# A change to a kernel

A Trainium2 kernel in raw Bass. Each change is traced through the code before it is run; then its result is given, and at the end why.

## The inputs

From the reference program:

~~~python
D_MODEL = 1024
BATCH = 1
SEQ = 1024
DEPTH = 1
DEC_BATCH = 8
DEC_SEQ = 1
PAST_LEN = 2048
PAGE_SIZE = 128
HEADS_A = 16
KV_HEADS_A = 4
GROUP_A = HEADS_A // KV_HEADS_A
HEAD_DIM_A = D_MODEL // HEADS_A
WINDOW = 128
HEADS_B = 4
DK_B = D_MODEL // 2 // HEADS_B
DV_B = D_MODEL // HEADS_B
GATE_RANK = 16
GATE_TEMP = 16.0
GLA_CHUNK = 64
PEER_HEADS = 8
N_KEYS = 128
N_EXPERTS = N_KEYS * N_KEYS
PEER_TOPK = 16
PEER_DKEY = 256
PEER_DHALF = PEER_DKEY // 2
PEER_BLOCK = 256
EPS = 1e-6
COLS = (HEADS_A * HEAD_DIM_A, KV_HEADS_A * HEAD_DIM_A, KV_HEADS_A * HEAD_DIM_A,
        HEADS_B * DK_B, HEADS_B * DK_B, HEADS_B * DV_B, HEADS_B * DV_B,
        GATE_RANK, D_MODEL, D_MODEL)
IN_COLS = sum(COLS)
kernel_name = "hybrid_swa_gla_peer_step"
_drawn_inputs = setup_inputs
def setup_inputs(seed: int = 0) -> dict:
    key = jax.random.key(seed)
    ks = jax.random.split(key, 20)
    f32 = jnp.float32
    nrm = lambda k, shape, scale: jax.random.normal(k, shape, f32) * scale
    return {
        "x_prompt": nrm(ks[0], (BATCH, SEQ, D_MODEL), 1.0),
        "x_sample": nrm(ks[1], (DEC_BATCH, DEC_SEQ, D_MODEL), 1.0),
        "cache_k_win": nrm(ks[2], (DEPTH, DEC_BATCH, WINDOW, KV_HEADS_A, HEAD_DIM_A), 1.0),
        "cache_v_win": nrm(ks[3], (DEPTH, DEC_BATCH, WINDOW, KV_HEADS_A, HEAD_DIM_A), 1.0),
        "state_gla": nrm(ks[4], (DEPTH, DEC_BATCH, HEADS_B, DK_B, DV_B), 1.0),
        "norm1_g": 1.0 + nrm(ks[5], (DEPTH, D_MODEL), 0.05),
        "w_in": nrm(ks[6], (DEPTH, D_MODEL, IN_COLS), D_MODEL ** -0.5),
        "w_gla_gate": nrm(ks[7], (DEPTH, GATE_RANK, HEADS_B * DK_B), GATE_RANK ** -0.5),
        "b_gla_gate": nrm(ks[8], (DEPTH, HEADS_B * DK_B), 0.1),
        "attn_sinks": nrm(ks[9], (DEPTH, HEADS_A), 0.5),
        "gla_norm_g": 1.0 + nrm(ks[10], (DEPTH, DV_B), 0.05),
        "w_out": nrm(ks[11], (DEPTH, D_MODEL, D_MODEL), D_MODEL ** -0.5),
        "norm2_g": 1.0 + nrm(ks[12], (DEPTH, D_MODEL), 0.05),
        "peer_wq": nrm(ks[13], (DEPTH, D_MODEL, PEER_HEADS * PEER_DKEY), D_MODEL ** -0.5),
        "peer_subkeys": nrm(ks[14], (DEPTH, PEER_HEADS, 2, N_KEYS, PEER_DHALF), PEER_DHALF ** -0.5),
        "peer_u": nrm(ks[15], (DEPTH, N_EXPERTS, D_MODEL), D_MODEL ** -0.5),
        "peer_v": nrm(ks[16], (DEPTH, N_EXPERTS, D_MODEL), 0.5),
        "final_norm_g": 1.0 + nrm(ks[17], (D_MODEL,), 0.05),
    }
def setup_inputs(seed=0):
    import zlib
    import numpy as np
    out = dict(_drawn_inputs(seed))
    spreads = {}
    factors = {}
    for name, (base, spread) in spreads.items():
        noise = np.random.default_rng([zlib.crc32(name.encode()), seed]).standard_normal(out[name].shape)
        drawn = base * np.exp(spread * noise) if base else spread * noise
        out[name] = __import__('jax').numpy.asarray(drawn.astype(out[name].dtype))
    for name, factor in factors.items():
        out[name] = (out[name] * factor).astype(out[name].dtype)
    return out
~~~

## The kernel

This version passes the check below. Parts that the changes do not touch are left out, as marked.

~~~python
# ... lines 1 to 3 stand in the diff
from contextlib import ExitStack
P = 128
D = 1024
KC = D // P
SEQ = 1024
NS = 8
TILES = SEQ // P
CHUNKS = 2
TC = TILES // CHUNKS
CT = TC * P
ST = TC
HA, KVH, HD, W = 16, 4, 64, 128
HB, DK, DV = 4, 128, 256
RANK = 16
GATE_TEMP = 16.0
EPS = 1e-6
PH, NK, TOPK = 8, 128, 16
NE = NK * NK
PAIRS = PH * TOPK
HC = 2 * PH
UC = 256
# ... lines 25 to 32 left out
SLOTS = 16
GROUPS = PAIRS // SLOTS
USES = TC * GROUPS + TC * 2 * GROUPS
ROUTE_GAPS = TC * 9 + TC + 1
# ... lines 37 to 44 stand in the diff
C_IOTA = C_MASK + 8 * 128
C_DIST_S = C_IOTA + 16
C_SLOPE_S = C_DIST_S + 128
# ... lines 48 to 66 left out
class Signal:
    def __init__(self, sem, keys):
        self.sem, self.keys, self.n = sem, {k: i + 1 for i, k in enumerate(keys)}, 0
    def at(self, key):
        return self.keys[key]
    def did(self, key):
        self.n += 1
        assert self.keys[key] == self.n, (key, self.keys[key], self.n)
        return 1
def tiles_of(c):
    return [(t, P) for t in range(TC)] + ([(ST, NS)] if c == 0 else [])
def pair_jobs(c):
    return [(0, 2, P), (2, 2, P)] + ([(ST, 1, NS)] if c == 0 else [])
def psum_jobs():
    jobs = []
    for c in range(CHUNKS):
# ... lines 83 to 103 left out
        if c == 0:
            jobs.append((("gateS",), "dve"))
        for n in range(2 * HB):
# ... lines 107 to 117 stand in the diff
                jobs += [(("vB", b, g), "dve") for g in range(2)]
        for kind, eng in (("rb", "dve"), ("gb", "act")):
            for u in range(4):
                jobs += tm(kind, u, eng)
        for t, _ in tiles_of(c):
            jobs += [(("uT", c, t, g), "act") for g in range(2)]
        for u in range(4):
# ... lines 125 to 132 stand in the diff
def sample_accumulations():
    return [("fmS",), ("ogS",), ("qS",)]
def build(nc, a, o):
# ... lines 136 to 139 left out
    with ctx:
        def sb(name, shape, dt=fp32):
            return ctx.enter_context(nc.sbuf_tensor(name, shape, dt))
        def sem(name):
            return ctx.enter_context(nc.semaphore(name))
# ... lines 145 to 147 left out
        arena = sb("arena", [P, 25 * 256])
        kaT = sb("kaT", [P, 2, P + CT])
        va = sb("va", [P, 1 + TC, KVH * HD])
        qbT = sb("qbT", [P, HB, CT])
        kbT = sb("kbT", [P, HB, CT])
        bTb = sb("bTb", [P, HB * CT])
        wring = sb("wring", [P, WR, KC, UC])
        Pbb = sb("Pbb", [P, 2 * 4 * 256])
# ... lines 156 to 161 stand in the diff
        picks = sb("picks", [P, 2, TILES, PAIRS])
        early_dots = sb("early_dots", [P, TC * PAIRS])
        gateS = sb("gateS", [NS, PAIRS])
        eidS = sb("eidS", [NS, PAIRS])
# ... lines 166 to 172 left out
        nTs = sb("nTs", [P, KC, NS])
# ... lines 174 to 197 left out
        ident = cst[:, C_ID:C_ID + P]
# ... lines 199 to 205 left out
        oa = big[:, 5 * D:10 * D].rearrange("p (t d) -> p t d", t=5)
        vog = big[:, 10 * D:15 * D].rearrange("p (t d) -> p t d", t=5)
        s0 = [big[:, 15 * D:16 * D].rearrange("p (h d) -> p h d", h=HB),
              Pbb[:, 0:D].rearrange("p (h d) -> p h d", h=HB)]
        nT = nTb[:, :].rearrange("p (k t) -> p k t", k=KC)
        qaT = arena[:, 0:8 * CT].rearrange("p (b t) -> p b t", b=8)
# ... lines 212 to 218 stand in the diff
        qh = arena[:, 5 * D:5 * D + 2 * CT].rearrange("p (n t) -> p n t", n=2)
        tmp = arena[:, 0:CT].rearrange("p (t n) -> p t n", t=TC)
        bT = bTb[:, :].rearrange("p (h t) -> p h t", h=HB)
        kTs = bTb[:, :].rearrange("p (q b s) -> p q b s", q=2, b=NS)
        keysT = bTb[:, :].rearrange("p (q n) -> p q n", q=HC)
# ... lines 224 to 226 left out
        sig = Pbb[:, D:2 * D].rearrange("p (n i c) -> p n i c", n=2, i=2)
# ... lines 228 to 235 left out
        bank = [ctx.enter_context(nc.psum_tensor(f"bank{i}", [P, 512], fp32)) for i in range(8)]
        RING = 6
        jobs = psum_jobs()
        full = Signal(sem("full"), [k for k, _ in jobs])
# ... lines 240 to 242 left out
        acc_full = Signal(sem("acc_full"), [("fmS",), ("qS",)])
        acc_free = Signal(sem("acc_free"), sample_accumulations())
        def B(key):
            return bank[number[key] % RING]
        def room(pe, key):
            n = number[key] - RING
            if n >= 0:
                before = jobs[n][0]
                pe.wait_ge(evac[owner[before]].sem, evac[owner[before]].at(before))
            return B(key)
        def emptied(eng, key):
            eng.wait_ge(evac[owner[key]].sem, evac[owner[key]].at(key))
# ... lines 255 to 257 left out
        CC = range(CHUNKS)
# ... lines 259 to 282 left out
        NG = 2 * HB
        gk = [(c, n) for c in CC for n in range(NG)]
        d_ready = Signal(sem("d_ready"), gk)
        e_ready = Signal(sem("e_ready"), gk)
        q_ready = Signal(sem("q_ready"), gk)
        k_ready = Signal(sem("k_ready"), gk)
        sc_ready = Signal(sem("sc_ready"), [(c, n, j) for c, n in gk for j in range(2)])
        s0a = Signal(sem("s0a"), range(NS))
        s0n = Signal(sem("s0n"), range(NS))
        ogb = Signal(sem("ogb"), range(NS))
        fmz = sem("fmz")
        knew = sem("knew")
        gates_k = [(k, c, u, p[0]) for c in CC for k in ("ga", "rb", "gb") for u in range(4) for p in pair_jobs(c)]
        sig_ready = Signal(sem("sig_ready"), gates_k)
# ... lines 297 to 303 stand in the diff
        n2_ready = Signal(sem("n2_ready"), both)
        n2_all = Signal(sem("n2_all"), [*CC])
        qS_ready = sem("qS_ready")
        sv_ready = Signal(sem("sv_ready"), [*CC])
        ex_ready = Signal(sem("ex_ready"), [*CC])
        picked = Signal(sem("picked"), both)
        routed = Signal(sem("routed"), [*CC])
        outs = Signal(sem("outs"), ["kSn", "kwin", "state"])
        gate_used = {k: i for i, k in enumerate(gates_k)}
# ... lines 313 to 317 left out
        ring = [big[:, r * D:(r + 1) * D] for r in range(SLOTS)]
        n2t, ht = nTb[:, 0:D], nTb[:, D:2 * D]
        acc = [nTb[:, 2 * D:3 * D], nTb[:, 3 * D:4 * D]]
        diag = [arena[:, k * P:(k + 1) * P] for k in range(SLOTS // 2)]
        gfb = arena[:, D:2 * D]
        dots, act_g, wgt = (arena[:, 2 * D + i * P:2 * D + (i + 1) * P] for i in range(3))
# ... lines 324 to 326 left out
        ix = sb("ix", [P, 2, SLOTS], u32)
        dg = sb("dg", [P, SLOTS])
        zero = arena[:, 2 * D + 3 * P:2 * D + 5 * P].bitcast(bf16)
        ixS = sb("ixS", [P, NS], u32)
        gT = sb("gT", [P, NS])
# ... lines 332 to 347 left out
        gathered = [sem(f"gathered{r}") for r in range(SLOTS)]
        slot_used = [sem(f"slot_used{r}") for r in range(SLOTS)]
        d_n2, d_h, d_gf, d_y = sem("d_n2"), sem("d_h"), sem("d_gf"), sem("d_y")
        n2_used, h_used = sem("n2_used"), sem("h_used")
        dots_ready, act_ready, wgt_ready = sem("dots_ready"), sem("act_ready"), sem("wgt_ready")
# ... lines 353 to 356 left out
        sx = {k: sem("sx_" + k) for k in ("T", "ix", "n2b", "dot", "gelu", "w", "v", "y", "rms", "out")}
# ... lines 358 to 361 left out
        def use(first, tile, phase, i, b):
            if first == 0:
                return tile * GROUPS + b + i * 2
            return tile * (2 * GROUPS) + (TC * GROUPS + phase * GROUPS + b) + i * 2
        def experts_pool(pool):
# ... lines 367 to 372 left out
            for first in (0, TC):
                if first:
                    pool.wait_ge(picked.sem, picked.at((CHUNKS - 1, TC - 1)))
                with pool.Fori(0, TC) as tile:
                    for phase in ((1,) if first == 0 else (0, 1)):
                        table = a["u"] if phase == 0 else a["v"]
                        with pool.Fori(0, GROUPS // 2) as i:
                            for b in range(2):
                                k = tile * PAIRS + i * (2 * SLOTS) + (first * PAIRS + b * SLOTS)
                                nc.gpsimd.tensor_copy(ix[:, b, :], eidx_f[:, bass.ds(k, SLOTS)]).then_inc(ix_ready, 1)
                                hold(pool, "pool", ix_ready, use(first, tile, phase, i, b) + 1)
                                for r in range(SLOTS):
                                    hold(pool, "pool", slot_used[r], use(first, tile, phase, i, b) + 1)
# ... lines 386 to 395 stand in the diff
                    .then_inc(gathered[r], 16)
            pool.wait_ge(d_out, 16 * N_OUT)
            for i in range(2):
                pool.wait_ge(d_st[i], 16 * (NS // 2))
        def experts_sp(sp):
            sp.wait_ge(evac["dve"].sem, evac["dve"].at(("s", CHUNKS - 1, HC - 1)))
# ... lines 402 to 422 left out
        def experts_dve(dve):
            v = nc.vector
            TT, STT = v.tensor_tensor, v.scalar_tensor_tensor
# ... lines 426 to 443 left out
            def sums(first, tile):
                dve.sem_inc(dots_ready, 1)
                v.memset(acc[0], 0.0)
                v.memset(acc[1], 0.0)
                dve.drain()
                dve.wait_ge(act_ready, tile + (first + 1))
# ... lines 450 to 463 stand in the diff
                dve.wait_ge(d_h, tile * 16 + (first * 16 + 16))
                TT(ysum, ysum, ht, ALU.add)
                dve.drain()
                dve.sem_inc(h_used, 1)
                dve.wait_ge(v_done, tile + (first + 1))
# ... lines 469 to 472 left out
                dve.sem_inc(y_sum, 1)
                dve.wait_ge(y_rms, tile + (first + 1))
                v.reciprocal(fs[:, 1:2], fs[:, 1:2])
                dve.drain()
                dve.wait_ge(y_free, tile + (first + 1))
                STT(yout, ysum, fs[:, 1:2], gfb, ALU.mult, ALU.mult).then_inc(y_out, 1)
# ... lines 479 to 496 stand in the diff
                    n = 2 * t + g
                    dve.wait_ge(sx["n2b"], n + 1)
                    x = ring[t][:, g * 512:(g + 1) * 512]
                    v.tensor_tensor_reduce(out=x, in0=x, in1=bank[1 + n % 4][:, :], scale=1.0, scalar=0.0, op0=ALU.mult, op1=ALU.add,
                                           accum_out=dS[:, t, g:g + 1]).then_inc(sx["dot"], 1)
# ... lines 502 to 521 left out
        def experts_act(act, route_exp):
            A = nc.scalar.activation
# ... lines 524 to 542 left out
            act.wait_ge(sx["dot"], 2 * NS + 1)
            A(aT[:, :], aT[:, :], ACT.Gelu).then_inc(sx["gelu"], 1)
            act.wait_ge(sx["y"], 1)
            A(ysq[0:NS, :], ysum[0:NS, :], ACT.Square, accum_out=fs[0:NS, 0:1])
            act.drain()
# ... lines 548 to 553 stand in the diff
                    pe.wait_ge(wgt_ready, tile + (first + 1))
                    for g in range(2):
                        mm(bank[6 + g][:, :], zero[:, 0:P], zero[:, :], start=True, stop=False)
                    with pe.Fori(0, GROUPS // 2) as i:
                        for b in range(2):
                            for k in range(SLOTS // 2):
# ... lines 560 to 562 left out
                                pe.wait_ge(gathered[r], use(first, tile, 1, i, b) * 16 + 16)
                                for g in range(2):
                                    last = mm(bank[6 + g][:, :], diag[k], ring[r][:, g * 512:(g + 1) * 512], start=False, stop=False)
                                last.then_inc(slot_used[r], 1)
# ... lines 567 to 574 stand in the diff
                    n = 2 * t + g
                    if n >= 4:
                        pe.wait_ge(sx["dot"], n - 3)
                    mm(bank[1 + n % 4][:, :], ident[0:NS, t:t + 1].broadcast_to((NS, P)), n2t[0:NS, g * 512:(g + 1) * 512],
                       start=True, stop=True).then_inc(sx["n2b"], 1)
# ... lines 580 to 589 left out
        def sample_attention_pe(pe):
            mm, tr = nc.tensor.matmul, nc.tensor.transpose
# ... lines 592 to 645 left out
        def sample_attention_dve(dve):
            v = nc.vector
            TT, TS, STT = v.tensor_tensor, v.tensor_scalar, v.scalar_tensor_tensor
# ... lines 649 to 695 left out
            dve.sem_inc(acc_free.sem, acc_free.did(("ogS",)))
        def route_tile(dve, c, t, R, gap=lambda: None):
# ... lines 698 to 795 left out
        def _(pool):
# ... lines 797 to 807 left out
            def ga_gate(c, u, p):
                p0, n, R = p
                key = ("ga", c, u, p0)
                pool.wait_ge(sig_ready.sem, sig_ready.at(key))
                x = oa[0:R, p0:p0 + n, u * UC:(u + 1) * UC]
                g.tensor_tensor(x, x, sig[0:R, gate_used[key] % 2, 0:n, :], ALU.mult).then_inc(sig_used.sem, sig_used.did(key))
            issued = [0]
            def early(to):
                while issued[0] < to:
                    e = issued[0]
                    t, k = e // PAIRS, e % PAIRS
                    if e == 0:
                        pool.wait_ge(d_scr[0], 64)
                        pool.wait_ge(d_st[0], 16 * (NS // 2))
                        pool.wait_ge(full.sem, full.at(("n2T", 0, ST, 1)))
                    if k == 0:
                        pool.wait_ge(picked.sem, picked.at((0, t)))
                    if k == ES:
                        pool.dma_start(n2e, o["n2"][t * P:(t + 1) * P, :].rearrange("p (a d) -> p a d", a=2)).then_inc(d_n2e, 16)
                    if e >= ES:
                        pool.wait_ge(early_used[e % ES], e // ES)
                    pool.indirect_dma_start(out=eslots[e % ES].rearrange("p a d -> p (a d)"), out_offset=None, in_=a["u"],
                                            in_offset=bass.IndirectOffsetOnAxis(ap=eidx[:, t, k:k + 1], axis=0))\
                        .then_inc(early_in[e % ES], 16)
                    issued[0] += 1
            def early_before(*point):
                early(min(early_at[point] + ES, TC * PAIRS))
            for c in CC:
# ... lines 836 to 844 left out
                for n in range(NG):
                    h, hf = n // 2, n % 2
                    if c:
                        early_before("gla", n, 0)
                    pool.wait_ge(e_ready.sem, e_ready.at((c, n)))
# ... lines 850 to 861 stand in the diff
                        if b == 0:
                            pool.wait_ge(sc_ready.sem, sc_ready.at((0, NG - 1, 1)))
# ... lines 864 to 879 left out
                    pool.wait_ge(outs.sem, outs.at("state"))
                    pool.dma_start(o["sp"].rearrange("h p d -> p h d"), state[:, :, :]).then_inc(d_out, 16)
                for u in range(4):
                    for p0, n, R in pair_jobs(c):
# ... lines 884 to 888 left out
                        g.tensor_tensor(x, x, sig[0:R, gate_used[key] % 2, 0:n, :], ALU.mult).then_inc(sig_used.sem, sig_used.did(key))
                        pool.wait_ge(sig_used.sem, sig_used.at(key))
                        gl = glag[0:R, :].rearrange("p (i d) -> p i d", i=1).broadcast_to((R, n, DV))
                        g.tensor_tensor(x, x, gl, ALU.mult).then_inc(gl_mul.sem, gl_mul.did(key))
                for u in range(4):
# ... lines 894 to 907 stand in the diff
                    early_before("n2", 0)
                pool.wait_ge(h_ready.sem, h_ready.at(c))
# ... lines 910 to 920 left out
        def _(pe):
            mm, tr = nc.tensor.matmul, nc.tensor.transpose
            def weights(c, kind, u):
                n = c * NU + UNITS.index((kind, u))
                pe.wait_ge(d_w[n % WR], 16 * (n // WR + 1))
                return wring[:, n % WR, :, :]
            def token_major(c, kind, u, p, lhs, lhs_s):
                p0, n, R = p
                w = wring[:, (c * NU + UNITS.index((kind, u))) % WR, :, :]
                key = (kind, c, u, p0)
                ps = room(pe, key)
                for i in range(n):
                    for k in range(KC):
                        x = lhs_s[:, k, :] if R == NS else lhs[:, k, (p0 + i) * P:(p0 + i + 1) * P]
                        last = mm(ps[0:R, i * UC:(i + 1) * UC], x, w[:, k, :], start=(k == 0), stop=(k == KC - 1))
                last.then_inc(full.sem, full.did(key))
                return last
# ... lines 938 to 948 left out
            for c in CC:
# ... lines 950 to 983 left out
                            last.then_inc(full.sem, full.did(("S", c, n, g)))
# ... lines 985 to 1024 left out
                    last.then_inc(full.sem, full.did(("gateS",)))
                emptied(pe, ("vb", c, 3, 2))
                for n in range(NG):
                    h, hf = n // 2, n % 2
                    pe.wait_ge(q_ready.sem, q_ready.at((c, n)))
                    pe.wait_ge(k_ready.sem, k_ready.at((c, n)))
                    for j in range(2):
                        col = slice(j * P, (j + 1) * P)
                        tok = slice((2 * hf + j) * P, (2 * hf + j + 1) * P)
                        for g in range(2):
# ... lines 1035 to 1038 left out
                                last = mm(ps[:, i * P:(i + 1) * P], kk, qq, start=True, stop=True)
                            last.then_inc(full.sem, full.did(("L", c, n, j, g)))
                    ps = room(pe, ("kdT", c, n))
# ... lines 1042 to 1052 stand in the diff
                        v = vog[:, t, h * DV:(h + 1) * DV]
                        ps = room(pe, ("og", c, n, j))
                        mm(ps[:, 0:DV], scTm(pe, c, n, j), v, start=True, stop=False)
                        if (n, j) != (0, 0):
                            before = (c, n, j - 1) if j else (c, n - 1, 1)
                            emptied(pe, ("st", *before))
                        mm(ps[:, 0:DV], Qd[:, 0, j * P:(j + 1) * P], state[:, h, :], start=False, stop=True)\
                            .then_inc(full.sem, full.did(("og", c, n, j)))
# ... lines 1061 to 1066 stand in the diff
                    for u in range(4):
# ... lines 1068 to 1074 stand in the diff
                    emptied(pe, ("uT", c, t, 1))
                for u in range(4):
                    unit(c, "wo", u)
                for t, R in tiles_of(c):
                    pe.wait_ge(n2_ready.sem, n2_ready.at((c, t)))
                    for g in range(2):
                        turn(("n2T", c, t, g), oa, t, R, g)
# ... lines 1082 to 1107 stand in the diff
                        ps = room(pe, ("sR", g))
                        for i in range(4):
                            last = mm(ps[0:NS, i * P:(i + 1) * P], qSs[:, 4 * g + i, :], keysT[:, 4 * g + i, :], start=True, stop=True)
                        last.then_inc(full.sem, full.did(("sR", g)))
            experts_pe(pe)
        @block.scalar
        def _(act):
            A = nc.scalar.activation
# ... lines 1116 to 1127 left out
            def sigmoid(kind, c, u, p):
                p0, n, R = p
                key = (kind, c, u, p0)
                ps = filled(act, key)
                s = gate_used[key]
                if s >= 2:
                    before = gates_k[s - 2]
                    act.wait_ge(sig_used.sem, sig_used.at(before))
                x = A(sig[0:R, s % 2, 0:n, :], ps[0:R, 0:n * UC].rearrange("p (i c) -> p i c", i=n), ACT.Sigmoid)
                x.then_inc(sig_ready.sem, sig_ready.did(key))
                if kind != "rb":
                    act.wait_ge(sig_ready.sem, sig_ready.at(key))
                    act.sem_inc(evac["act"].sem, evac["act"].did(key))
# ... lines 1141 to 1148 left out
            for c in CC:
# ... lines 1150 to 1225 left out
                A(Tt, Tt, ACT.Ln, bias=1.0).then_inc(t_ready.sem, t_ready.did(c))
                if c == 0:
# ... lines 1228 to 1256 stand in the diff
                        act.wait_ge(d_s0[b % 2], 16 * (b // 2 + 1))
                        for h in range(HB):
                            last = A(s0[b % 2][:, h, :], s0[b % 2][:, h, :], ACT.Copy, scale=aS[:, h, b:b + 1])
                        act.drain()
                        act.sem_inc(s0a.sem, s0a.did(b))
                    act.wait_ge(acc_free.sem, acc_free.at(("ogS",)))
# ... lines 1263 to 1288 left out
        def _(dve):
            v = nc.vector
            TT, TS, STT = v.tensor_tensor, v.tensor_scalar, v.scalar_tensor_tensor
            def done(x, key):
                return x.then_inc(evac["dve"].sem, evac["dve"].did(key))
# ... lines 1294 to 1296 left out
            def early(*point):
                k = len(points)
                points.append(point)
                assert EARLY[k][0] == point or EARLY[k][0] == point + (k,)
                products(EARLY[k][1])
# ... lines 1302 to 1314 left out
            for c in CC:
# ... lines 1316 to 1347 left out
                for n in range(NQ + 2):
                    if n < NQ:
                        t, q, s = n // 4, n % 4, n % 4
                        for g in range(2):
                            key = ("S", c, n, g)
                            ps = filled(dve, key)
                            if g == 0 and n >= 2:
                                dve.wait_ge(full.sem, full.at(("PT", c, n - 2, 1)))
                            for i in range(2):
# ... lines 1357 to 1373 stand in the diff
                        key = ("O", c, m)
# ... lines 1375 to 1387 stand in the diff
                    ps = filled(dve, ("kwin",))
                    done(v.tensor_copy(kwin, ps[:, 0:KVH * HD]), ("kwin",))
                    dve.wait_ge(evac["dve"].sem, evac["dve"].at(("kwin",)))
                    dve.sem_inc(outs.sem, outs.did("kwin"))
# ... lines 1392 to 1412 left out
                def differences(n):
                    h, hf = n // 2, n % 2
# ... lines 1415 to 1427 stand in the diff
                    h, hf = n // 2, n % 2
                    if n == 0:
                        differences(0)
# ... lines 1431 to 1438 stand in the diff
                        for g in range(2):
                            key = ("L", c, n, j, g)
                            ps = filled(dve, key)
# ... lines 1442 to 1464 stand in the diff
                    dve.sem_inc(outs.sem, outs.did("state"))
                dve.wait_ge(ssO.sem, ssO.at(c))
                v.reciprocal(rsO[:, :, :], rsO[:, :, :])
                dve.drain()
                for u in range(4):
                    for p0, n, R in pair_jobs(c):
# ... lines 1471 to 1476 left out
                        done(last, key)
                        dve.drain()
# ... lines 1479 to 1487 stand in the diff
                        ps = filled(dve, key)
                        x = xh[0:R, p0:p0 + n, u * UC:(u + 1) * UC]
# ... lines 1490 to 1530 left out
                    dve.wait_ge(acc_full.sem, acc_full.at(("qS",)))
# ... lines 1532 to 1541 left out
    at = HA * HD
# ... lines 1543 to 1556 left out
    w_in, w_out, wq = x["w_in"][0], x["w_out"][0], x["peer_wq"][0]
# ... lines 1558 to 1586 left out
~~~

## The check

Each version is built for the chip and then run in the instruction-level simulator with its race detector on. The run must end, and the outputs must be finite and agree with the reference within bounds. A version can fail by a data race, a semaphore race, a deadlock, NaN or inf, wrong values, a read of memory that it has not written, or a refusal by the build. The simulator fills memory that was never written with NaN and refuses most reads of bytes that still belong to an earlier tile.

## Change 1, to the kernel above

~~~diff
--- before.py
+++ after.py
@@ -1,3 +1,4 @@
+import itertools
 import numpy as np
 import concourse.bass as bass
 from concourse import mybir
@@ -37,8 +38,9 @@
 N_OUT = 3 + 1 + 2 + 1
 EARLY = ([(("route", i), 2) for i in range(ROUTE_GAPS)]
          + [x for n in range(4 * TC + 2)
-            for x in ([(("scores", n), 4)] if n < 4 * TC else []) + ([(("values", n - 2), 4)] if n >= 2 else [])]
-         + [(("gla", n, i), (3, 4, 4, 3)[i]) for n in range(2 * HB) for i in range(4)]
+            for x in ([(("scores", n, i), 1) for i in range(4)] if n < 4 * TC else [])
+            + ([(("values", n - 2, i), 2) for i in range(2)] if n >= 2 else [])]
+         + [(("gla", n, i), (2, 1, 2, 1, 2, 1, 2, 3)[i]) for n in range(2 * HB) for i in range(8)]
          + [(("rb", i), 4) for i in range(8)] + [(("gb", i), 6) for i in range(8)]
          + [(("wo", i), 2) for i in range(6)] + [(("n2", 0), 4)] + [(("best", q), 3) for q in range(HC)])
 C_ID, C_DIST, C_RESET, C_MASK = 0, 128, 384, 512
@@ -107,11 +109,11 @@
             for j in range(2):
                 jobs += [(("L", c, n, j, g), "dve") for g in range(2)]
             jobs += [(("kdT", c, n), "act")]
+            for j in range(2):
+                jobs += [(("og", c, n, j), "act"), (("st", c, n, j), "dve")]
             for p in pair_jobs(c):
                 if (p[0] != 0) == n % 2:
                     jobs.append((("ga", c, n // 2, p[0]), "act"))
-            for j in range(2):
-                jobs += [(("og", c, n, j), "act"), (("st", c, n, j), "dve")]
         if c == 0:
             jobs.append((("kSt",), "dve"))
             for b in range(NS):
@@ -125,8 +127,9 @@
             jobs += tm("wo", u, "dve")
         for t, _ in tiles_of(c):
             jobs += [(("n2T", c, t, g), "act") for g in range(2)]
-        for q in range(HC):
-            jobs += [(("q", c, q), "act"), (("s", c, q), "dve")]
+        for q in range(HC + 1):
+            jobs += [(("q", c, q), "act")] if q < HC else []
+            jobs += [(("s", c, q - 1), "dve")] if q >= 1 else []
         if c == 0:
             jobs += [(("sR", g), "dve") for g in range(4)]
     return jobs
@@ -156,6 +159,7 @@
         glag = sb("glag", [P, DV])
         state = sb("state", [P, HB, DV])
         scT = sb("scT", [P, 2, P])
+        E0b = sb("E0b", [P, 256])
         kdTok = sb("kdTok", [P, 2, P])
         val = sb("val", [P, 1 + TC, HC, TOPK])
         idx = sb("idx", [P, 1 + TC, HC, TOPK], u32)
@@ -212,7 +216,8 @@
         PT = arena[:, 4096:6144].rearrange("p (n g c) -> p n g c", n=2, g=2)
         Y = arena[:, 0:HB * CT].rearrange("p (h t) -> p h t", h=HB)
         Tt = arena[:, HB * CT:2 * HB * CT].rearrange("p (h t) -> p h t", h=HB)
-        E = arena[:, 0:9 * 256].rearrange("p (l t) -> p l t", l=9)
+        E = arena[:, 0:8 * 256].rearrange("p (l t) -> p l t", l=8)
+        E0 = [arena[:, 8 * 256:9 * 256], E0b[:, :]]
         Qd = arena[:, 9 * 256:17 * 256].rearrange("p (l t) -> p l t", l=8)
         Kd = arena[:, 17 * 256:25 * 256].rearrange("p (l t) -> p l t", l=8)
         junkO = arena[:, 0:5 * D].rearrange("p (t h d) -> p t h d", t=5, h=HB)
@@ -297,7 +302,7 @@
         sig_used = Signal(sem("sig_used"), gates_k)
         rb_mul = Signal(sem("rb_mul"), [k for k in gates_k if k[0] == "rb"])
         gl_mul = Signal(sem("gl_mul"), [k for k in gates_k if k[0] == "rb"])
-        gb_mul = Signal(sem("gb_mul"), [k for k in gates_k if k[0] == "gb"])
+        u_ready = Signal(sem("u_ready"), [*CC])
         ssO = Signal(sem("ssO"), [*CC])
         rstdO = Signal(sem("rstdO"), [*CC])
         h_ready = Signal(sem("h_ready"), [*CC])
@@ -386,10 +391,9 @@
                                     pool.indirect_dma_start(out=ring[r], out_offset=None, in_=table,
                                                             in_offset=bass.IndirectOffsetOnAxis(ap=ix[:, b, r:r + 1], axis=0))\
                                         .then_inc(gathered[r], 16)
+            pool.wait_ge(sx["ix"], 1)
             for r in range(SLOTS):
                 pool.wait_ge(slot_used[r], USES + 1)
-            pool.wait_ge(sx["ix"], 1)
-            for r in range(SLOTS):
                 table = a["u"] if r < NS else a["v"]
                 pool.indirect_dma_start(out=ring[r], out_offset=None, in_=table,
                                         in_offset=bass.IndirectOffsetOnAxis(ap=ixS[:, r % NS:r % NS + 1], axis=0))\
@@ -450,14 +454,22 @@
                 k = (tile + first) * PAIRS
                 TT(wgt, act_g, gate_f[:, k:k + PAIRS] if first == 0 else gate_f[:, bass.ds(k, PAIRS)], ALU.mult).then_inc(wgt_ready, 1)
                 dve.drain()
-                with dve.Fori(0, GROUPS // 2) as i:
-                    for b in range(2):
-                        for r in range(1, SLOTS, 2):
-                            s = acc[(r // 2) % 2]
-                            dve.wait_ge(slot_used[(r - 4) % SLOTS], use(first, tile, 1, i, b) + (2 if r >= 4 else 1))
-                            dve.wait_ge(gathered[r], use(first, tile, 1, i, b) * 16 + 16)
-                            STT(s, ring[r], wgt[:, bass.ds(i * (2 * SLOTS) + (b * SLOTS + r), 1)], s, ALU.mult, ALU.add)\
-                                .then_inc(slot_used[r], 1)
+                def odd_slots(before, w):
+                    for r in range(1, SLOTS, 2):
+                        s = acc[(r // 2) % 2]
+                        dve.wait_ge(slot_used[(r - 4) % SLOTS], before + (2 if r >= 4 else 1))
+                        dve.wait_ge(gathered[r], before * 16 + 16)
+                        STT(s, ring[r], w(r), s, ALU.mult, ALU.add).then_inc(slot_used[r], 1)
+                if first == 0:
+                    groups = iter(range(GROUPS))
+                    def group():
+                        for j in itertools.islice(groups, 1):
+                            odd_slots(tile * GROUPS + j, lambda r: wgt[:, j * SLOTS + r:j * SLOTS + r + 1])
+                    route_tile(dve, CHUNKS - 1, tile, P, group)
+                else:
+                    with dve.Fori(0, GROUPS // 2) as i:
+                        for b in range(2):
+                            odd_slots(use(first, tile, 1, i, b), lambda r: wgt[:, bass.ds(i * (2 * SLOTS) + (b * SLOTS + r), 1)])
                 dve.drain()
                 TT(ysum, acc[0], acc[1], ALU.add)
                 dve.drain()
@@ -479,18 +491,18 @@
                 dve.drain()
             for t in range(TC):
                 v.tensor_copy(dots, early_dots[:, t * PAIRS:(t + 1) * PAIRS])
-                route_tile(dve, CHUNKS - 1, t, P)
+                dve.drain()
                 sums(0, t)
             gates(dve, CHUNKS - 1)
+            dve.wait_ge(sx["T"], 1)
+            v.tensor_copy(ixS[:, :], bank[0][:, 0:NS])
+            v.tensor_copy(gT[:, :], bank[0][:, NS:2 * NS])
+            dve.drain()
+            dve.sem_inc(sx["ix"], 1)
             with dve.Fori(0, TC) as tile:
                 hold(dve, "dve", d_n2, tile * 16 + 16)
                 products(tile)
                 sums(TC, tile)
-            dve.wait_ge(sx["T"], 1)
-            v.tensor_copy(ixS[:, :], bank[0][:, 0:NS])
-            v.tensor_copy(gT[:, :], bank[0][:, NS:2 * NS])
-            dve.drain()
-            dve.sem_inc(sx["ix"], 1)
             for t in range(NS):
                 dve.wait_ge(gathered[t], USES * 16 + 16)
                 for g in range(2):
@@ -548,6 +560,9 @@
             A(fs[0:NS, 1:2], fs[0:NS, 0:1], ACT.Sqrt, scale=1.0 / D, bias=epst[0:NS, 0:1]).then_inc(sx["rms"], 1)
         def experts_pe(pe):
             mm, tr = nc.tensor.matmul, nc.tensor.transpose
+            emptied(pe, ("s", CHUNKS - 1, HC - 1))
+            tr(bank[0][:, 0:NS], eidS[:, :], ident[0:NS, 0:NS])
+            tr(bank[0][:, NS:2 * NS], gateS[:, :], ident[0:NS, 0:NS]).then_inc(sx["T"], 1)
             for first in (0, TC):
                 with pe.Fori(0, TC) as tile:
                     pe.wait_ge(v_free, tile + (first + 1))
@@ -567,8 +582,6 @@
                     for g in range(2):
                         last = mm(bank[6 + g][:, :], zero[:, 0:P], zero[:, :], start=False, stop=True)
                     last.then_inc(v_done, 1)
-            tr(bank[0][:, 0:NS], eidS[:, :], ident[0:NS, 0:NS])
-            tr(bank[0][:, NS:2 * NS], gateS[:, :], ident[0:NS, 0:NS]).then_inc(sx["T"], 1)
             pe.wait_ge(d_n2, TC * 16 + 16)
             for t in range(NS):
                 for g in range(2):
@@ -850,12 +863,16 @@
                     if n >= 1:
                         pool.wait_ge(full.sem, full.at(("kdT", c, n - 1)))
                     kb = kbT[:, h:h + 1, hf * 256:(hf + 1) * 256].broadcast_to((P, 8, 256))
-                    g.tensor_tensor(Kd, E[:, 1:9, :], kb, ALU.mult).then_inc(k_ready.sem, k_ready.did((c, n)))
+                    g.tensor_tensor(Kd, E, kb, ALU.mult).then_inc(k_ready.sem, k_ready.did((c, n)))
                     if c:
-                        early_before("gla", n, 2)
-                    for p in pair_jobs(c):
-                        if (p[0] != 0) == n % 2:
-                            ga_gate(c, n // 2, p)
+                        early_before("gla", n, 3)
+                    if n:
+                        for p in pair_jobs(c):
+                            if (p[0] != 0) == (n - 1) % 2:
+                                ga_gate(c, (n - 1) // 2, p)
+                for p in pair_jobs(c):
+                    if (p[0] != 0) == (NG - 1) % 2:
+                        ga_gate(c, (NG - 1) // 2, p)
                 pool.dma_start(keysT, a["keysT"]).then_inc(d_keys[c], 16)
                 if c == 0:
                     for b in range(NS):
@@ -894,14 +911,11 @@
                     for p0, n, R in pair_jobs(c):
                         key = ("gb", c, u, p0)
                         x = vog[0:R, p0:p0 + n, u * UC:(u + 1) * UC]
-                        y = oa[0:R, p0:p0 + n, u * UC:(u + 1) * UC]
                         if c:
                             early_before("gb", 2 * u + p0 // 2)
                         pool.wait_ge(sig_ready.sem, sig_ready.at(key))
                         pool.wait_ge(gl_mul.sem, gl_mul.at(("rb", c, u, p0)))
-                        g.tensor_tensor(x, x, sig[0:R, gate_used[key] % 2, 0:n, :], ALU.mult).then_inc(gb_mul.sem, gb_mul.did(key))
-                        pool.wait_ge(gb_mul.sem, gb_mul.at(key))
-                        g.tensor_tensor(y, y, x, ALU.add).then_inc(sig_used.sem, sig_used.did(key))
+                        g.tensor_tensor(x, x, sig[0:R, gate_used[key] % 2, 0:n, :], ALU.mult).then_inc(sig_used.sem, sig_used.did(key))
                 pool.wait_ge(sig_used.sem, sig_used.at(key))
                 pool.dma_start(g2b, a["g2"].partition_broadcast(P)).then_inc(d_g2[c], 16)
                 if c:
@@ -1042,11 +1056,6 @@
                     for j in range(2):
                         last = tr(ps[:, j * P:(j + 1) * P], Kd[:, 7, j * P:(j + 1) * P], ident)
                     last.then_inc(full.sem, full.did(("kdT", c, n)))
-                    if n % 2 == 0:
-                        weights(c, "ga", n // 2)
-                    for p in pair_jobs(c):
-                        if (p[0] != 0) == n % 2:
-                            token_major(c, "ga", n // 2, p, nT, nTs)
                     emptied(pe, ("kdT", c, n))
                     for j in range(2):
                         t = 2 * hf + j
@@ -1061,6 +1070,11 @@
                         ps = room(pe, ("st", c, n, j))
                         mm(ps[:, 0:DV], kdTok[:, j, :], v, start=True, stop=True)\
                             .then_inc(full.sem, full.did(("st", c, n, j)))
+                    if n % 2 == 0:
+                        weights(c, "ga", n // 2)
+                    for p in pair_jobs(c):
+                        if (p[0] != 0) == n % 2:
+                            token_major(c, "ga", n // 2, p, nT, nTs)
                 if c == 0:
                     sample_gla_pe(pe)
                 for kind in ("rb", "gb"):
@@ -1068,7 +1082,7 @@
                         unit(c, kind, u)
                 for i, (t, R) in enumerate(tiles_of(c)):
                     if i == 0:
-                        pe.wait_ge(sig_used.sem, sig_used.at(("gb", c, 3, pair_jobs(c)[-1][0])))
+                        pe.wait_ge(u_ready.sem, u_ready.at(c))
                     for g in range(2):
                         turn(("uT", c, t, g), oa, t, R, g)
                 for t, R in tiles_of(c):
@@ -1082,26 +1096,29 @@
                 for t, R in tiles_of(c):
                     emptied(pe, ("n2T", c, t, 1))
                 pe.wait_ge(d_keys[c], 16)
-                for q in range(HC):
-                    if q % 2 == 0:
-                        w = weights(c, "wq", q // 2)
-                    lhs = [w[:, k, (q % 2) * P:(q % 2 + 1) * P] for k in range(KC)]
-                    ps = room(pe, ("q", c, q))
-                    if c == 0:
-                        if q == 0:
-                            pe.wait_ge(acc_free.sem, acc_free.at(("ogS",)))
+                for q in range(HC + 1):
+                    if q < HC:
+                        if q % 2 == 0:
+                            w = weights(c, "wq", q // 2)
+                        lhs = [w[:, k, (q % 2) * P:(q % 2 + 1) * P] for k in range(KC)]
+                        ps = room(pe, ("q", c, q))
+                        if c == 0:
+                            if q == 0:
+                                pe.wait_ge(acc_free.sem, acc_free.at(("ogS",)))
+                            for k in range(KC):
+                                last = mm(bank[6][:, q * NS:(q + 1) * NS], lhs[k], nTs[:, k, :], start=(k == 0), stop=(k == KC - 1))
+                            if q == HC - 1:
+                                last.then_inc(acc_full.sem, acc_full.did(("qS",)))
                         for k in range(KC):
-                            last = mm(bank[6][:, q * NS:(q + 1) * NS], lhs[k], nTs[:, k, :], start=(k == 0), stop=(k == KC - 1))
-                        if q == HC - 1:
-                            last.then_inc(acc_full.sem, acc_full.did(("qS",)))
-                    for k in range(KC):
-                        last = mm(ps[:, :], lhs[k], nT[:, k, :], start=(k == 0), stop=(k == KC - 1))
-                    last.then_inc(full.sem, full.did(("q", c, q)))
-                    emptied(pe, ("q", c, q))
-                    ps = room(pe, ("s", c, q))
-                    for t in range(TC):
-                        last = mm(ps[:, t * P:(t + 1) * P], qh[:, q % 2, t * P:(t + 1) * P], keysT[:, q, :], start=True, stop=True)
-                    last.then_inc(full.sem, full.did(("s", c, q)))
+                            last = mm(ps[:, :], lhs[k], nT[:, k, :], start=(k == 0), stop=(k == KC - 1))
+                        last.then_inc(full.sem, full.did(("q", c, q)))
+                    if q >= 1:
+                        m = q - 1
+                        emptied(pe, ("q", c, m))
+                        ps = room(pe, ("s", c, m))
+                        for t in range(TC):
+                            last = mm(ps[:, t * P:(t + 1) * P], qh[:, m % 2, t * P:(t + 1) * P], keysT[:, m, :], start=True, stop=True)
+                        last.then_inc(full.sem, full.did(("s", c, m)))
                 if c == 0:
                     pe.wait_ge(qS_ready, 1)
                     for g in range(4):
@@ -1228,29 +1245,33 @@
                     A(tS[:, :, :], tS[:, :, :], ACT.Ln, bias=1.0).then_inc(aS_out, 1)
                     act.wait_ge(aS_in, 2)
                     A(aS[:, :, :], yS[:, :, :], ACT.Exp, scale=1.0 / GATE_TEMP)
+                def decays(n):
+                    h, hf = n // 2, n % 2
+                    act.wait_ge(d_ready.sem, d_ready.at((c, n)))
+                    if n == 0:
+                        act.drain()
+                    A(E0[n % 2], bT[:, h, hf * 256:(hf + 1) * 256], ACT.Exp, scale=1.0 / GATE_TEMP)
+                    A(E, E, ACT.Exp, scale=1.0 / GATE_TEMP)
+                    act.drain()
+                    act.sem_inc(e_ready.sem, e_ready.did((c, n)))
+                decays(0)
                 for n in range(NG):
                     h, hf = n // 2, n % 2
-                    act.wait_ge(d_ready.sem, d_ready.at((c, n)))
-                    if n:
-                        emptied(act, ("st", c, n - 1, 1))
-                        act.wait_ge(q_ready.sem, q_ready.at((c, n - 1)))
-                    A(E[:, 0, :], bT[:, h, hf * 256:(hf + 1) * 256], ACT.Exp, scale=1.0 / GATE_TEMP)
-                    A(E[:, 1:9, :], E[:, 1:9, :], ACT.Exp, scale=1.0 / GATE_TEMP)
-                    act.drain()
-                    act.sem_inc(e_ready.sem, e_ready.did((c, n)))
                     key = ("kdT", c, n)
                     ps = filled(act, key)
                     if n:
                         act.wait_ge(full.sem, full.at(("st", c, n - 1, 1)))
                     copy(kdTok[:, :, :], key, ps[:, 0:2 * P].rearrange("p (j c) -> p j c", j=2))
-                    for p in pair_jobs(c):
-                        if (p[0] != 0) == n % 2:
-                            sigmoid("ga", c, n // 2, p)
                     for j in range(2):
                         key = ("og", c, n, j)
                         ps = filled(act, key)
                         act.wait_ge(full.sem, full.at(("st", c, n, j)))
                         copy(vog[:, 2 * hf + j, h * DV:(h + 1) * DV], key, ps[:, 0:DV])
+                    if n + 1 < NG:
+                        decays(n + 1)
+                    for p in pair_jobs(c):
+                        if (p[0] != 0) == n % 2:
+                            sigmoid("ga", c, n // 2, p)
                 if c == 0:
                     act.drain()
                     for b in range(NS):
@@ -1357,17 +1378,21 @@
                                 last = STT(Pb[:, n % 2, 2 * g + i, :], dist, SL[4 * q + 2 * g + i], ps[:, i * 256:(i + 1) * 256],
                                            ALU.mult, ALU.add)
                             done(last, key)
+                            if c:
+                                early("scores", n, g)
                         dve.drain()
                         if c == 0 and t == 0:
                             v.memset(Pb[:, n % 2, :, 0:P], NEG)
                             dve.drain()
                         v.tensor_reduce(mx[:, s, :], Pb[:, n % 2, :, :], axis=AX.X, op=ALU.max)
                         dve.drain()
+                        if c:
+                            early("scores", n, 2)
                         STT(nm[:, s, :], mx[:, s, :], -1.0, nsink[:, 4 * q:4 * q + 4], ALU.mult, ALU.min)
                         dve.drain()
                         TT(sk[:, s, :], nm[:, s, :], nsink[:, 4 * q:4 * q + 4], ALU.subtract).then_inc(nm_ready.sem, nm_ready.did((c, n)))
                         if c:
-                            early("scores", n)
+                            early("scores", n, 3)
                     if n >= 2:
                         m = n - 2
                         t, q, s = m // 4, m % 4, m % 4
@@ -1375,13 +1400,15 @@
                         ps = filled(dve, key)
                         TT(rden[:, s, :], rsum[:, s, :], esink[:, s, :], ALU.add)
                         dve.drain()
+                        if c:
+                            early("values", m, 0)
                         v.reciprocal(rden[:, s, :], rden[:, s, :])
                         dve.drain()
                         done(TT(oa[:, t, q * 256:(q + 1) * 256].rearrange("p (i d) -> p i d", i=4),
                                 ps[:, 0:256].rearrange("p (i d) -> p i d", i=4),
                                 rden[:, s, :].rearrange("p (i o) -> p i o", o=1).broadcast_to((P, 4, HD)), ALU.mult), key)
                         if c:
-                            early("values", m)
+                            early("values", m, 1)
                 if c == 0:
                     sample_attention_dve(dve)
                 if c == CHUNKS - 1:
@@ -1415,13 +1442,13 @@
                     b = bT[:, h, hf * 256:(hf + 1) * 256]
                     for l in range(LV):
                         m = (P // 2) >> l
-                        e = E[:, 1 + l, :].rearrange("p (n two m) -> p n two m", two=2, m=m)
+                        e = E[:, l, :].rearrange("p (n two m) -> p n two m", two=2, m=m)
                         bb = b.rearrange("p (n two m) -> p n two m", two=2, m=m)
                         edge = bb[:, :, 0, m - 1:m].broadcast_to((P, P // m, m))
                         TT(e[:, :, 1, :], bb[:, :, 1, :], edge, ALU.subtract)
                         TT(e[:, :, 0, :], edge, bb[:, :, 0, :], ALU.subtract)
                     b2 = b.rearrange("p (j t) -> p j t", j=2)
-                    TT(E[:, 8, :].rearrange("p (j t) -> p j t", j=2), b2[:, :, P - 1:P].broadcast_to((P, 2, P)), b2, ALU.subtract)
+                    TT(E[:, 7, :].rearrange("p (j t) -> p j t", j=2), b2[:, :, P - 1:P].broadcast_to((P, 2, P)), b2, ALU.subtract)
                     dve.drain()
                     dve.sem_inc(d_ready.sem, d_ready.did((c, n)))
                 for n in range(NG):
@@ -1431,8 +1458,11 @@
                     dve.wait_ge(e_ready.sem, e_ready.at((c, n)))
                     if n:
                         dve.wait_ge(full.sem, full.at(("og", c, n - 1, 1)))
-                    qb = qbT[:, h:h + 1, hf * 256:(hf + 1) * 256].broadcast_to((P, 8, 256))
-                    TT(Qd, E[:, 0:8, :], qb, ALU.mult).then_inc(q_ready.sem, q_ready.did((c, n)))
+                    qb = qbT[:, h:h + 1, hf * 256:(hf + 1) * 256]
+                    TT(Qd[:, 1:8, :], E[:, 0:7, :], qb.broadcast_to((P, 7, 256)), ALU.mult)
+                    TT(Qd[:, 0:1, :], E0[n % 2].rearrange("p (o t) -> p o t", o=1), qb, ALU.mult)
+                    dve.drain()
+                    dve.sem_inc(q_ready.sem, q_ready.did((c, n)))
                     if c:
                         early("gla", n, 0)
                     for j in range(2):
@@ -1442,23 +1472,27 @@
                             done(TT(M1[:, 4 * g:4 * g + 4, :], ps[:, :].rearrange("p (l t) -> p l t", l=4), masks[:, 4 * g:4 * g + 4, :],
                                     ALU.mult), key)
                         dve.drain()
+                        if c:
+                            early("gla", n, 1 + 2 * j)
                         if n:
                             dve.wait_ge(full.sem, full.at(("og", c, n - 1, j)))
                         v.tensor_reduce(scT[:, j, :], M1.rearrange("p l t -> p t l"), axis=AX.X, op=ALU.add)\
                             .then_inc(sc_ready.sem, sc_ready.did((c, n, j)))
                         dve.drain()
                         if c:
-                            early("gla", n, 1 + j)
+                            early("gla", n, 2 + 2 * j)
                     for j in range(2):
                         key = ("st", c, n, j)
                         ps = filled(dve, key)
-                        done(STT(state[:, h, :], state[:, h, :], E[:, 0, j * P + P - 1:j * P + P], ps[:, 0:DV], ALU.mult, ALU.add), key)
+                        done(STT(state[:, h, :], state[:, h, :], E0[n % 2][:, j * P + P - 1:j * P + P], ps[:, 0:DV], ALU.mult, ALU.add), key)
                         dve.drain()
+                        if c:
+                            early("gla", n, 5 + j)
                     if n + 1 < NG:
                         dve.wait_ge(k_ready.sem, k_ready.at((c, n)))
                         differences(n + 1)
                     if c:
-                        early("gla", n, 3)
+                        early("gla", n, 7)
                 if c == 0:
                     sample_gla_dve(dve)
                 else:
@@ -1479,9 +1513,17 @@
                         dve.sem_inc(rb_mul.sem, rb_mul.did(key))
                         if c:
                             early("rb", 2 * u + p0 // 2)
-                if c:
-                    for i in range(8):
-                        early("gb", i)
+                for u in range(4):
+                    for p0, n, R in pair_jobs(c):
+                        key = ("gb", c, u, p0)
+                        if c:
+                            early("gb", 2 * u + p0 // 2)
+                        dve.wait_ge(sig_used.sem, sig_used.at(key))
+                        x = vog[0:R, p0:p0 + n, u * UC:(u + 1) * UC]
+                        y = oa[0:R, p0:p0 + n, u * UC:(u + 1) * UC]
+                        TT(y, y, x, ALU.add)
+                dve.drain()
+                dve.sem_inc(u_ready.sem, u_ready.did(c))
                 for u in range(4):
                     for p0, n, R in pair_jobs(c):
                         key = ("wo", c, u, p0)
~~~

### Trace

1. Hunks in order.
- `EARLY`: the `scores`, `values` and `gla` points are split finer.
- `psum_jobs`: `ga` moves after `og`/`st`, and `q`/`s` are staggered by one.
- `E0b`: a new [P,256] fp32 tile. `E` shrinks to 8 planes and `E0` is a pair.
- `gb_mul` is replaced by `u_ready`.
- Expert pool: the `sx["ix"]` wait moves earlier.
- Expert DVE: `odd_slots`, with `route_tile` interleaved; `ixS`/`gT` are copied earlier.
- Expert PE: the bank 0 transposes move to the start.
- Main pool: `Kd` reads `E`, `ga_gate` is delayed by one n, and the `gb` add is removed.
- Main PE: `ga` moved, the `uT` wait is `u_ready`, `q`/`s` are pipelined.
- ACT: `decays(n+1)` goes before `sigmoid`.
- DVE: new early points, plane shifts, a two-part `Qd`, and the `gb` add.

2. EARLY totals. Scores: 4×1 against 4. Values: 2×2 against 4. GLA: 2+1+2+1+2+1+2+3 = 14 against 3+4+4+3 = 14. DVE calls scores g=0, g=1, 2, 3; values 0, 1; gla 0, then 1,2 (j=0), 3,4 (j=1), 5,6, then 7. All match `EARLY[k][0] == point`. The printed pool calls `("gla", n, 0)` and `("gla", n, 3)` name existing points. Pool lines 836 to 844 are left out.

3. PSUM order in GLA. `full` needs L×4, kdT, og0, st0, og1, st1, ga; PE now issues exactly that. ACT evacuates kdT, og0, og1, ga, in list order; DVE does L, st. With six banks, c=0 and n odd (two ga jobs), the next L00 reuses og0, L01 st0, L10 og1, L11 st1 and kdT the first ga. ACT runs `sigmoid(n)` before it reads kdT(n+1), so that room is granted. For n even, og0(n+1) reuses ga(n), also evacuated before kdT(n+1).

4. Does the delayed `ga_gate` starve the two `sig` slots? For c=0, n=0 makes index 0, n=1 makes 1 and 2, n=2 makes 3, n=3 makes 4 and 5. Index 2 waits for use of 0, which pool does in iteration 1 after `e_ready(1)`, given by ACT in iteration 0. Index 5 waits for use of 3, done in pool iteration 3 after `e_ready(3)`, which ACT gives before `sigmoid` at n=2. Last: index 11 waits for 9 (n=6), used in pool iteration 7. The remaining `ga_gate(7)` stands after the loop. No cycle.

5. Does `decays(n+1)` close a cycle? It waits `d_ready(n+1)`, given after DVE's st(n,1) and `k_ready(n)`. Both og(n) copies are already issued on ACT, and pool does Kd(n) before the `ga_gate` of n-1. Of the state updates of n, PE's og(n,1) needs only st(n,0). In chunk 1, pool's gathers wait for products of earlier points only, and `d_ready(n)` precedes point `(n-1,7)`. At n=7, DVE needs three products from point 3 to reach st(7,0); then st(7,1) fills, ACT finishes og and sigmoid, and pool goes on. That asks for `ES` of at least 3; its value is left out. For smaller n, pool's next gate depends only on n-1.

6. E0 lifetimes. Decay n writes `E0[n%2]`. Its previous readers are the Qd and `st` instructions of n-2, on DVE. `d_ready(n)` comes at the end of DVE iteration n-1, after drains, so the removed `emptied(st)` and `q_ready` waits are replaced. Slot 1 at chunk 1 is likewise behind `d_ready`. `E0[0]` is arena 2048:2304, the head of `Tt` (2048:4096). ACT writes it only after `d_ready(c,0)`, and `act.drain()` covers its own Ln. DVE differences write 0:2048, the `Y` region, after `t_ready`. The writer of each new plane precedes its reader through `e_ready`.

7. Plane arithmetic. Differences fill E[0..6] and E[7]. Qd[1:8] = E[0:7]·q, equal to old E[1:8]; Qd[0] = E0·q; Kd = E·k, equal to old E[1:9]. `Kd[:,7]` still holds the chunk-end decay, and the state update reads E0 at column j·128+127. Two DVE writes are followed by `dve.drain()` before `q_ready`. Operand shapes are (P,7,256) and (P,1,256), SBUF fp32, legal. Kd(n) is waited by `k_ready` before `differences(n+1)` overwrites E.

8. `gb` add. Pool multiplies `x` and increments `sig_used` on completion. DVE waits `sig_used.at(key)`, adds into `oa`, drains, and increments `u_ready`; PE waits it before `uT`. The earlier `ga` writes of `oa` were by pool and sit below that count. Is the g2b DMA now too early? Its wait ensures that `sig` is free, and the add does not read `sig`. Where `g2b` lies is left out. Early points gb k run before the wait for gb k, while pool at gb k needs products of points below k only, which need gb k-1 at most. No cycle.

9. q/s pipeline. PE fills q0, q1, s0, q2, s1, ..., q15, s14, s15, the listed order. Can q(m+2) overwrite `qh[m%2]` while s(m) reads it? ACT's read of q(m+2) needs `full` past q(m+2), and s(m) stands before that in the order. The Trainium skill (TensorE page) says that matmuls complete in program order, so it closes. `qS` still signals at q=15.

10. `odd_slots`. The first tile has `before` = 0..7, equal to `use(0, tile, 1, i, b)` = tile·8+b+2i; tile 3 gives 24..31. For r=1, `slot_used[13]` reaches before+1 from the previous group, so the same accumulator is ordered across groups. For r=5 the wait is before+2 on slot 1, this group's own. The weight column j·16+r ends at 127. `group` emits one group per gap, and 8 are needed. `ROUTE_GAPS = TC * 9 + TC + 1` points to nine gaps per routed tile, but the body of `route_tile` is left out. The lambda is used at once, so j binds right.

11. Does routing scratch hit `acc` or `wgt`? The early route points run in chunk 1 before scores, so `route_tile` already works beside live chunk data; its buffers are unseen. Pool's first half gathers chunk 0 picks, and the second waits `picked` of (1,3), which `sums(0,3)` gives mid-way without needing second-half gathers. The `dots` copy now has its own drain before `dots_ready`.

12. Bank 0 transposes. PE waits for the evacuation of s(1,15). q15 was emptied earlier, so every ring bank is free. Later uses seen are banks 6, 7 and 1 to 4. DVE waits `sx["T"]`, then copies 8+8 columns. `ixS` and `gT` have their own tiles. Are `eidS` and `gateS` written by then? The sample rows belong to chunk 0, and the `TC + 1` extra gaps suggest their gates run among the early points of chunk 1, before s(1,15) on DVE; those lines are left out. Pool waits `sx["ix"]` before using `ixS`, and DVE reaches that increment without needing the sample gathers.

13. Semaphore count is level (`gb_mul` out, `u_ready` in). `E0b` adds 1 KiB per partition; the total cannot be formed.

14. No printed line yields a fault. The riskiest new access is ACT writing `E0[(n+1)%2]` one step ahead; `act.wait_ge(d_ready.sem, d_ready.at((c, n)))` closes it, as `d_ready` follows all reads of that slot. The remainder of risk sits in unseen gaps and aliases. The forecast is a pass.

Verdict before the run: it passes the check (chance of passing: 82 in 100).

### Result

The version passed the check.

## Why change 1 passed

A near version failed with a data race:

~~~text
RaceCondition: Single-core race (core 0)
READ(arena) without proper synchronization with prior op WRITE(arena) which is DVE instruction #2981, but this READ is only synchronized with DVE instructions through #2980.
Prior Instruction I-14456 : DVE TensorCopy wait:S[d_gf]>=16 out=[dt.float32@arena_set+2048:[[6400, 128], [1, 128]]] in=[dt.float32@early_dots_set:[[512, 128], [1, 128]]] 
Current Instruction I-9947 : ACT Activation wait:S[dots_ready]>=R[Activation_tmp_9944] out=[dt.float32@arena_set+2176:[[6400, 128], [1, 128]]] in=[dt.float32@arena_set+2048:[[6400, 128], [1, 128]], 0, 1, 0] func=ActivationFunctionType.Gelu  update:S[act_ready]++1
~~~

From that version to this one:

~~~diff
--- before.py
+++ after.py
@@ -492,4 +492,5 @@
             for t in range(TC):
                 v.tensor_copy(dots, early_dots[:, t * PAIRS:(t + 1) * PAIRS])
+                dve.drain()
                 sums(0, t)
             gates(dve, CHUNKS - 1)
~~~

The place that could most easily break is the hand-off of `dots` to ScalarE. The change takes `route_tile(dve, CHUNKS - 1, t, P)` out from between `v.tensor_copy(dots, ...)` and `sums(0, t)`. The first line of `sums` is `dve.sem_inc(dots_ready, 1)`, which is not attached to the copy. The line `dve.drain()` put in that place makes the copy finish before the increment.

The near version lacks only that drain. Its message names the pair: the DVE TensorCopy from `early_dots` into arena+2048, which is `dots` (2 * D = 2048), and the ACT Gelu that reads 2048 and writes 2176, which is `act_g`. The ACT wait on `dots_ready` covers DVE only through #2980, while the copy is #2981. The copy's source has no offset, so it is the one for t = 0.

The message agrees with the Trainium skill (PSUM page): a sequencer increment may fire while the engine instruction before it is in flight, and an increment placed on a drain waits for the idle engine. In the kernel before the change, the drains inside `route_tile` likely gave the order; its body is left out.

The other new hand-offs keep their order too: `dve.drain()` stands before `q_ready` and `u_ready`, and `d_ready` guards `E0[n % 2]`. No run on a chip is shown.

The trace in hindsight. The forecast was right. Step 11 decided it with "The `dots` copy now has its own drain before dots_ready", though it did not say why the drain is needed, and step 14 called the `E0` write the riskiest access instead. Step 5 rested on the unseen value of `ES`, step 8 on the place of `g2b`, step 10 on an inferred count of gaps in `route_tile`, step 11 on unseen scratch buffers, and step 12 on unseen writers of `eidS` and `gateS`. The pass settles these doubts for the simulated run only.

To carry over. When a block is moved out from between an engine write and a standalone `sem_inc`, check whether the block held the drain that ordered them, and that a drain, or the engine's own wait on the write's increment, still stands between the write and the `sem_inc`.
